# A change to a kernel

A Trainium2 kernel in Tile. Each change is traced through the code before it is run; then its result is given, and at the end why.

## The inputs

From the reference program:

~~~python
D_MODEL = 1024
BATCH = 1
SEQ = 2048
DEPTH = 1
HEAD_DIM = 64
A_HEADS = 6
A_WIDTH = A_HEADS * HEAD_DIM
GMLP_CHUNK = 128
POOL_WINDOWS = (2, 4, 8, 16)
B_GROUPS = len(POOL_WINDOWS)
B_GROUP_DIM = 64
B_WIDTH = B_GROUPS * B_GROUP_DIM
DILATED_CONFIGS = ((128, 1), (512, 4), (2048, 16))
C_HEADS_PER_GROUP = 2
C_GROUPS = len(DILATED_CONFIGS)
C_HEADS = C_GROUPS * C_HEADS_PER_GROUP
C_WIDTH = C_HEADS * HEAD_DIM
C_OUT_WIDTH = C_HEADS_PER_GROUP * HEAD_DIM
MIX_WIDTH = A_WIDTH + B_WIDTH + C_WIDTH
IN_WIDTH = 2 * A_WIDTH + B_WIDTH + 3 * C_WIDTH
OUT_WIDTH = A_WIDTH + B_WIDTH + C_OUT_WIDTH
N_BUCKETS = 32
MAX_DISTANCE = 1024
MEM_LEN = 256
X_HEADS = 4
X_HEAD_DIM = D_MODEL // X_HEADS
D_FF = 128 * ((8 * D_MODEL // 3 + 127) // 128)
CONV_WIDTH = 3
EPS = 1e-6
NEG_INF = -1e30
kernel_name = "hybrid_gmlp_pool_dilated_encoder"
~~~

The reference program's inputs, by name, type and shape:

~~~text
x: float32 [1, 2048, 1024]
mem: float32 [1, 256, 1024]
rel_table: float32 [32, 6]
mem_norm_g: float32 [1024]
norm_mix_g: float32 [1, 1024]
w_in: float32 [1, 1024, 2176]
b_in: float32 [1, 2176]
gmlp_v_g: float32 [1, 6, 64]
gmlp_w_s: float32 [1, 6, 128, 128]
gmlp_b_s: float32 [1, 6, 128]
pool_w: float32 [1, 4, 64, 64]
pool_b: float32 [1, 4, 64]
pool_scale: float32 [1, 256]
w_out: float32 [1, 768, 1024]
b_out: float32 [1, 1024]
norm_mem_g: float32 [1, 1024]
xattn_w_q: float32 [1, 1024, 1024]
xattn_w_kv: float32 [1, 1024, 2048]
xattn_w_o: float32 [1, 1024, 1024]
xattn_b_o: float32 [1, 1024]
norm_ffn_g: float32 [1, 1024]
ffn_w_up: float32 [1, 1024, 5632]
ffn_b_up: float32 [1, 5632]
ffn_conv_w: float32 [1, 3, 5632]
ffn_conv_b: float32 [1, 5632]
ffn_w_down: float32 [1, 2816, 1024]
ffn_b_down: float32 [1, 1024]
final_norm_g: float32 [1024]
~~~

## The kernel

This version passes the check below. Parts that the changes do not touch are left out, as marked.

~~~python
import math
from contextlib import ExitStack
import numpy as np
import concourse.bass as bass
import concourse.tile as tile
from concourse import mybir
from concourse.masks import make_identity
F32 = mybir.dt.float32
F32R = mybir.dt.float32r
I32 = mybir.dt.int32
AF = mybir.ActivationFunctionType
ALU = mybir.AluOpType
AX = mybir.AxisListType
PSUM = bass.MemoryType.PSUM
DRAM = bass.MemoryType.DRAM
P = 128
S = 2048
D = 1024
KD = D // P
NS = S // P
FF = 2816
NF = FF // P
EPS = 1e-6
WARM = 12
PT = ((2, 3, 4, 5, 6, 7), (0, 1, 2, 3, 4, 5, 6, 7), (1, 3, 5))
class Ctx:
    def __init__(self, tc, const):
        self.tc, self.nc = tc, tc.nc
        self.ident = const.tile([P, P], F32, name="ident")
        make_identity(self.nc, self.ident)
        self.ones = const.tile([P, P], F32, name="ones")
        self.nc.vector.memset(self.ones, 1.0)
        self.nc.scalar.activation(self.ones, self.ones, AF.Copy)
        with tc.tile_pool(name="warm", bufs=1, space=PSUM) as pw:
            pt = pw.tile([P, P], F32, name="pt")
            for _ in range(WARM):
                self.nc.tensor.matmul(pt, self.ones, self.ones, start=True, stop=True)
        self.r3 = const.tile([P, NS], F32, name="r3")
    def pools(self, es):
        def pool(name, bufs, **k):
            if k.get("space") != DRAM:
                k["reuse_waits"] = "tile"
            return es.enter_context(self.tc.tile_pool(name=name, bufs=bufs, **k))
        return pool
    def rsqrt(self, pool, ss, n, width, tag):
        nc = self.nc
        v = pool.tile([P, n], F32, name="rs_v", tag="rs_v" + tag)
        y = pool.tile([P, n], F32, name="rs_y", tag="rs_y" + tag)
        c = pool.tile([P, n], F32, name="rs_c", tag="rs_c" + tag)
# ... lines 50 to 52 left out
        for _ in range(3):
# ... lines 54 to 57 left out
    def rows_of(self, pool, psum, sq, n, out, scale):
        nc = self.nc
        pt = psum.tile([P, 2 * n], F32, name="pr", tag="pt")
        for j in range(n):
            nc.tensor.matmul(pt[:, 2 * j:2 * j + 2], sq[:, j * P:(j + 1) * P], self.ones[:, :2], start=True, stop=True)
        ss = pool.tile([P, n], F32, name="ssx", tag="ssx")
        nc.vector.tensor_copy(ss, pt.rearrange("p (n t) -> p n t", t=2)[:, :, 0])
        r = self.rsqrt(pool, ss, n, D, "x")
        nc.vector.tensor_scalar(out, r, scale, None, op0=ALU.mult)
    def spread(self, pool, pt, r):
        nc = self.nc
        for j in range(r.shape[1]):
            dg = pool.tile([P, P], F32, name="diag", tag="diag", bufs=2)
            nc.vector.tensor_scalar(dg, self.ident, r[:, j:j + 1], 1.0, op0=ALU.mult, op1=ALU.mult)
            nc.tensor.matmul(pt[:, j * P:(j + 1) * P], self.ones, dg, start=True, stop=True)
    def split_w(self, pool, src, hi_tag, name, n, hi_eng="pool", lo_eng="dve"):
        nc = self.nc
        hi = pool.tile([P, n], F32R, name=name + "h", tag=hi_tag + "h")
        lo = pool.tile([P, n], F32R, name=name + "l", tag=hi_tag + "l")
        if hi_eng == "pool":
            nc.gpsimd.tensor_scalar(hi, src, 1.0, 1.0, op0=ALU.mult, op1=ALU.mult)
        else:
            nc.scalar.activation(hi, src, AF.Copy)
        eng = nc.vector if lo_eng == "dve" else nc.gpsimd
        eng.tensor_tensor(lo, src, hi.bitcast(F32), op=ALU.subtract)
        return hi, lo
    def turn(self, out, src, rows=range(4)):
        pre = (slice(None),) * (len(src.shape) - 2)
        for a in rows:
            for b in range(4):
                ra, rb = slice(32 * a, 32 * a + 32), slice(32 * b, 32 * b + 32)
                self.nc.vector.transpose(out[(rb, *pre, ra)], src[(ra, *pre, rb)])
    def mm3(self, out, a, b, start, stop):
        mm = self.nc.tensor.matmul
        mm(out, a[0], b[0], start=start, stop=False)
        mm(out, a[0], b[1], start=False, stop=False)
        mm(out, a[1], b[0], start=False, stop=stop)
def ffn(cx, x2, w_up, b_up, conv, w_down, b_down, gn, g_fin, out):
    tc, nc = cx.tc, cx.nc
    H = S // 2
    with ExitStack() as es:
# ... lines 99 to 113 left out
        vec = cx.late.tile([P, 5, 2 * NF], F32, name="vec")
        nc.sync.dma_start(vec[:, 0:1], b_up)
        nc.sync.dma_start(vec[:, 1:5], conv)
        gk = cx.late.tile([P, 3, KD], F32, name="gk")
        for i, t in enumerate((gn, b_down, g_fin)):
            nc.sync.dma_start(gk[:, i], t)
        eps = one.tile([P, 1], F32, name="eps")
        nc.gpsimd.memset(eps, EPS)
        carry = one.tile([P, 2 * NF, 4], F32, name="carry")
        cols = {0: [(0, 342), (342, 342), (684, 342)], 1: [(1026, 342), (1368, 340), (1708, 340)]}
        last = [None]
        def load_w(pl, tag, src):
            st = stp.tile([P, D], F32, name="st", tag="st")
            last[0] = nc.sync.dma_start(st, src)
            return cx.split_w(pl, st, tag, tag, D)
        def prep_cols(ti, start, n):
            if start < H:
                rb = cx.rb[:, start:start + n]
            else:
                s0, s1 = start // P, (start + n + P - 1) // P
                rt = xq.tile([P, 342], F32, name="rt", tag="x", bufs=4)
                pt = pst.tile([P, 512], F32, name="pt", tag="pt")
# ... lines 136 to 138 left out
            hi = hp.tile([P, KD, 342], F32R, name="hth", tag=f"ht{ti}h")
            lo = hp.tile([P, KD, 342], F32R, name="htl", tag=f"ht{ti}l")
            for k in range(KD):
                pl, tag = (tp, "t") if start >= H and k % 2 else (xq, "x")
                xt = pl.tile([P, 342], F32, name="xt", tag=tag)
# ... lines 144 to 149 left out
        def up_tile(half, f, hts):
            wups.append(wups.pop(0))
            wh, wl = load_w(wups[-1], "wu", w_up[f])
            u = up.tile([P, H + 4], F32, name="u", tag="u")
# ... lines 154 to 159 left out
            for i, (c0, n) in enumerate(cols[half]):
# ... lines 161 to 163 left out
                pu = psu.tile([P, 512], F32, name="pu", tag="pu")
# ... lines 165 to 172 left out
            for i in range(2):
                b = i * 512
                t = tp.tile([P, 512], F32, name="t", tag="t")
# ... lines 176 to 181 left out
        def act_tile(half, f, hts, pl=actp, tag="a"):
# ... lines 183 to 186 left out
            ah = pl.tile([P, H], F32R, name="ah", tag=tag + "h")
            al = pl.tile([P, H], F32R, name="al", tag=tag + "l")
# ... lines 189 to 194 left out
        def down(acc, acts, wds, order):
            for d, c0, n in order:
                dl = slice(d * P, (d + 1) * P)
                sl = slice(c0, c0 + n)
                pd = psd.tile([P, 512], F32, name="pd", tag="pd")
                for j, (a, w) in enumerate(zip(acts, wds)):
                    cx.mm3(pd[:, :n], (w[0][:, dl], w[1][:, dl]), (a[0][:, sl], a[1][:, sl]), j == 0, j == len(acts) - 1)
                nc.vector.tensor_tensor(acc[:, d, sl], acc[:, d, sl], pd[:, :n], op=ALU.add)
        def load_acc(half):
            acc = accp.tile([P, KD, H], F32, name="acc", tag="acc")
            for d in range(KD):
                nc.sync.dma_start(acc[:, d], x2[d * P:(d + 1) * P, half * H:(half + 1) * H])
                nc.scalar.activation(acc[:, d], acc[:, d], AF.Identity, bias=gk[:, 1, d:d + 1])
            return acc
        def final(half, acc, c0, n, pool_tiles):
            cs = slice(c0, c0 + n)
            def work():
                if n <= 256:
                    return xq.tile([P, 256], F32, name="fw", tag="x")[:, :n]
                return tp.tile([P, 512], F32, name="fw", tag="t")[:, :n]
            apart = n <= 256
            sq = tp.tile([P, 512], F32, name="sq", tag="sq", bufs=1)[:, :n]
# ... lines 217 to 222 left out
            pr = pst.tile([P, 512], F32, name="pr", tag="pt")
# ... lines 224 to 229 left out
            r = sm.tile([P, m], F32, name="fr", tag="fr")
            v = sm.tile([P, m], F32, name="fv", tag="fv")
# ... lines 232 to 237 left out
            rb = (psu if half else pst).tile([P, 512], F32, name="rb", tag="pu" if half else "pt")[:, :n]
# ... lines 239 to 254 left out
        for half in range(2):
# ... lines 256 to 276 left out
            else:
                for t, (c0, n) in enumerate(((0, 512), (512, 256), (768, 256))):
                    down(acc, *pend, [(d, c0, n) for d in range(KD)])
                    final(half, acc, c0, n, PT[t])
DIL = (1, 4, 16)
WB = 384
SB = 2
ZB = 7
def mix_in(cx, x_t, gn, w_t, b_t, w_a, b_a, v_g, w_s, b_s, rel, onehot, mrow, tt, pw, pb, psc, edge, invw, zt, yt):
    tc, nc = cx.tc, cx.nc
    AH = 6
    AW = 384
    with ExitStack() as es:
# ... lines 290 to 295 left out
        wtp = pool("a_wt", 2)
        evp = pool("a_ev", 2)
        sm = pool("a_s", 2)
        pp = pool("a_pp", 1)
        stp = pool("a_st", 2)
        pst = pool("a_pst", 2, space=PSUM, side="right")
        ps = pool("a_ps", 5, space=PSUM)
        psp = pool("a_psp", 1, space=PSUM)
        dr = pool("a_dr", 1, space=DRAM)
        gk = one.tile([P, KD], F32, name="gk")
        nc.sync.dma_start(gk, gn)
        def load_w(pl, tag, src, n=D, **k):
            st = stp.tile([P, D], F32, name="st", tag="st")
            nc.sync.dma_start(st[:, :n], src)
            return cx.split_w(pl, st[:, :n], tag, tag, n, **k)
        def load_x(c):
            cs = slice(c * 512, (c + 1) * 512)
            xs = hp.tile([P, KD, 512], F32, name="xs", tag="hth") if c == 0 else None
            hi = hp.tile([P, KD, 512], F32R, name="hth", tag="hth")
            lo = hp.tile([P, KD, 512], F32R, name="htl", tag="htl")
            for k in range(KD):
                xt = xp.tile([P, 512], F32, name="xt", tag="xt") if c else xs[:, k]
                nc.sync.dma_start(xt, x_t[k * P:(k + 1) * P, cs])
                nc.scalar.activation(hi[:, k], xt, AF.Copy, scale=gk[:, k:k + 1])
                nc.vector.scalar_tensor_tensor(lo[:, k], xt, gk[:, k:k + 1], hi[:, k].bitcast(F32),
                                               op0=ALU.mult, op1=ALU.subtract)
                if c:
                    add_square(k, xt)
            return (hi, lo), xs
        sq = sqp.tile([P, 512], F32, name="sq")
        def add_square(k, xt):
            if k == 0:
                nc.scalar.activation(sq, xt, AF.Square)
            else:
                nc.scalar.activation(xt, xt, AF.Square)
                nc.gpsimd.tensor_tensor(sq, sq, xt, op=ALU.add)
        def stats():
            r = sm.tile([P, 4], F32, name="r4", tag="r4")
            cx.rows_of(sm, pst, sq, 4, r, 1.0)
            pt = pst.tile([P, 512], F32, name="pt", tag="pt")
            cx.spread(sm, pt, r)
            rb = hp.tile([P, 512], F32, name="rb", tag="rb")
            nc.scalar.activation(rb, pt, AF.Copy)
            return r, rb
        def t_block(b, ht, w=None):
            wh, wl = w or load_w(wtp, "wt", w_t[b])
            pz = ps.tile([P, 512], F32, name="pz", tag="pz")
            for k in range(KD):
                sl = slice(k * P, (k + 1) * P)
                cx.mm3(pz, (wh[:, sl], wl[:, sl]), (ht[0][:, k], ht[1][:, k]), k == 0, k == KD - 1)
            return pz
        def t_out(c, b, pz, rb):
            d = DIL[(b - 2) % 3] if b >= 2 else 1
            n = 512 // d
            zr = evp.tile([P, 512], F32, name="zr", tag="zr")
            nc.vector.tensor_tensor(zr, pz, rb, op=ALU.mult)
            z = evp.tile([P, d, n], F32, name="zt", tag="zt")
            nc.scalar.activation(z, zr.rearrange("p (l r) -> p r l", r=d), AF.Identity, bias=bt[:, b:b + 1])
            nc.scalar.dma_start(zt[b].rearrange("p (r l) -> p r l", r=d)[:, :, c * n:(c + 1) * n], z)
        def za(c, ht, r):
            u = vp.tile([P, 4, AH, 64], F32, name="u", tag="u")
            v = vp.tile([P, 4, AH, 64], F32, name="v", tag="v")
            for j in range(4):
                for i, t in ((1, v), (0, u)):
                    pz = ps.tile([P, 512], F32, name="pz", tag="pz")
                    for k in range(KD):
                        sl = slice(j * P, (j + 1) * P)
                        cx.mm3(pz[:, :AW], (ht[0][:, k, sl], ht[1][:, k, sl]),
                               tuple(w[:, k % 2, :] for w in wa[i][k // 2]), k == 0, k == KD - 1)
                    tj = t[:, j].rearrange("p h e -> p (h e)")
                    nc.vector.scalar_tensor_tensor(tj, pz[:, :AW], r[:, j:j + 1], ba[:, i * AW:(i + 1) * AW],
                                                   op0=ALU.mult, op1=ALU.add)
                    nc.scalar.activation(tj, tj, AF.Gelu_apprx_tanh)
            sq = vp.tile([P, 4, AH, 64], F32, name="vsq", tag="vl")
            nc.scalar.activation(sq, v, AF.Square)
            ss = sm.tile([P, 4, AH], F32, name="vss", tag="vss")
            nc.vector.tensor_reduce(ss, sq, axis=AX.X, op=ALU.add)
            r = cx.rsqrt(sm, ss.rearrange("p n h -> p (n h)"), 4 * AH, 64, "v")
            r4 = r.rearrange("p (n h) -> p n h", n=4)
            nc.vector.tensor_tensor(v, v, r4.unsqueeze(3).to_broadcast([P, 4, AH, 64]), op=ALU.mult)
            nc.vector.tensor_tensor(v, v, vg.rearrange("p (h e) -> p h e", h=AH).unsqueeze(1)
                                    .to_broadcast([P, 4, AH, 64]), op=ALU.mult)
            vh = vp.tile([P, 4, AH, 64], F32R, name="vh", tag="vh")
            vl = vp.tile([P, 4, AH, 64], F32R, name="vl", tag="vl")
            nc.scalar.activation(vh, v, AF.Copy)
            nc.vector.tensor_tensor(vl, v, vh.bitcast(F32), op=ALU.subtract)
            return u, vh, vl
        def gate(c, u, vh, vl):
            for h in range(AH):
                pg = pst.tile([P, 512], F32, name="pt", tag="pt")
                p4 = pg[:, :256].rearrange("p (n e) -> p n e", n=4)
                sl = slice(h * P, (h + 1) * P)
                cx.mm3(p4, (ws[0][:, sl], ws[1][:, sl]), (vh[:, :, h], vl[:, :, h]), True, True)
                nc.vector.scalar_tensor_tensor(u[:, :, h], p4, bs[:, h:h + 1], u[:, :, h], op0=ALU.add, op1=ALU.mult)
            y = vp.tile([P, 3, 512], F32, name="yt", tag="v")
            def turn(i):
                cx.turn(y.rearrange("p i (j s) -> p j i s", j=4),
                        u.rearrange("p j h e -> p j (h e)").rearrange("p j (i c) -> p j i c", i=3), (i,))
                if i == 3:
                    for i in range(3):
                        nc.scalar.dma_start(yt[i][:, c * 512:(c + 1) * 512], y[:, i])
            return turn
        def pool_params(i):
            bw = pp.tile([P, P], F32, name="bw", tag="bw")
            nc.gpsimd.memset(bw, 0.0)
            for a in range(2):
                nc.sync.dma_start(bw[a * 64:(a + 1) * 64, a * 64:(a + 1) * 64], pw[2 * i + a])
            w = cx.split_w(pp, bw, f"pw{i}", f"pw{i}", P)
            vec = pp.tile([P, 20], F32, name=f"pvec{i}")
            nc.sync.dma_start(vec[:, 0:1], pb[:, i:i + 1])
            nc.sync.dma_start(vec[:, 1:2], psc[:, i:i + 1])
            nc.sync.dma_start(vec[:, 2:3], invw[:, i:i + 1])
            nc.sync.dma_start(vec[:, 4:20], edge[:, i, :])
            return w, vec
        PN, M = 256, 8
        def pooling(i, c):
# ... lines 412 to 414 left out
            z = pp.tile([P, n], F32, name="z", tag="pz")
# ... lines 416 to 423 left out
            for step in range(2 + 2 * i):
# ... lines 425 to 427 left out
                dst = pp.tile([P, n], F32, name=f"s{step % 2}", tag=f"ps{step % 2}")
# ... lines 429 to 441 left out
        def pooled(c, parts):
            pt = psp.tile([P, 512], F32, name="pp", tag="pp")
            c0 = c * PN
            for i, hl in enumerate(parts):
                cx.mm3(pt[:, i * PN:(i + 1) * PN], pparams[i][0], hl, True, True)
            for i, hl in enumerate(parts):
                vec = pparams[i][1]
                yo = pp.tile([P, PN], F32, name="yo", tag=f"ps{i}")
                nc.vector.tensor_scalar(yo, pt[:, i * PN:(i + 1) * PN], vec[:, 0:1], vec[:, 1:2], op0=ALU.add, op1=ALU.mult)
                nc.scalar.dma_start(yt[3 + i][:, c0:c0 + PN], yo)
        wa = [[], []]
        def load_wa(i, q):
            wa[i].append(tuple(t.rearrange("p (k c) -> p k c", k=2)
                               for t in load_w(one, f"wa{i}{q}", w_a[i, :, q * 768:(q + 1) * 768], 768)))
        def bias_rows():
            rt = sm.tile([32, 6], F32, name="rt", bufs=1)
            nc.sync.dma_start(rt, rel)
            for g in range(3):
                oh = evp.tile([32, WB], F32, name="oh", tag="zt")
                nc.sync.dma_start(oh, onehot[g])
                pr = pst.tile([2, WB], F32, name="pr", tag="pt")
                nc.tensor.matmul(pr, rt[:, 2 * g:2 * g + 2], oh, start=True, stop=True)
                mr = evp.tile([2, WB], F32, name="mr", tag="zt")
                nc.sync.dma_start(mr, mrow.to_broadcast([2, WB]))
                nc.vector.tensor_tensor(mr, pr, mr, op=ALU.add)
                rd = dr.tile([2, WB], F32, name=f"rd{g}")
                nc.scalar.dma_start(rd, mr)
                for a in range(2):
                    nc.scalar.dma_start(tt[g, a, :P * WB].rearrange("(q w) -> q w", w=WB),
                                        rd[a:a + 1, :].to_broadcast([P, WB]))
        def load_gmlp():
            ba = one.tile([P, 2 * AW], F32, name="ba")
            nc.sync.dma_start(ba, b_a.to_broadcast([P, 2 * AW]))
            for i in (1, 0):
                for q in range(4):
                    load_wa(i, q)
            vg = one.tile([P, AW], F32, name="vg")
            nc.sync.dma_start(vg, v_g.to_broadcast([P, AW]))
            bs = one.tile([P, AH], F32, name="bs")
            nc.sync.dma_start(bs, b_s)
            return ba, vg, bs, load_w(one, "ws", w_s, AH * P)
        todo, ready, held, turns = [], [], [], []
        w0 = load_w(wtp, "wt", w_t[0])
        ht, xs = load_x(0)
        bt = pp.tile([P, 11], F32, name="bt")
        nc.sync.dma_start(bt, b_t)
        st = None
        for c in range(4):
            g = nxt = None
            for b, blk in enumerate((0, 1, 4, 7, 10, 3, 6, 9, 2, 5, 8)):
                if b == (ZB if c == 0 else 0):
                    if c == 0:
                        ba, vg, bs, ws = load_gmlp()
                    g = za(c, ht, st[0])
                pz = t_block(blk, ht, w0 if c == b == 0 else None)
                held.append((c, blk, pz))
                if c == 0 and b == SB:
                    for k in range(KD):
                        add_square(k, xs[:, k])
                    st = stats()
                if st:
                    for a in held:
                        t_out(*a, st[1])
                    held = []
                if b == 4 and c < 3:
                    nxt = load_x(c + 1)
                if b == (ZB + 2 if c == 0 else 2):
                    f = gate(c, *g)
                    turns = [(f, i) for i in range(4)]
                for _ in range(2 if c == 0 else 1):
                    if turns:
                        f, i = turns.pop(0)
                        f(i)
# ... lines 515 to 529 left out
            if nxt:
                ht, _ = nxt
                st = stats()
MJ = 1
UJ = (3, 3, 1)
KV_AT = (1, 1, 1, 1, 0, 1, 1, 1, 1, 0, 0, 0)
def mixer(cx, zt, yt, tt, mem, mem_t, gm, w_kv, w_qt, w_o, gx, a_d, vo_d, open_proj):
    tc, nc = cx.tc, cx.nc
    with ExitStack() as es:
        ek = ExitStack()
        pool = cx.pools(ek)
        st = pool("m_st", 3, side="right")
        kwp = pool("m_kw", 3, side="right")
        memp = pool("m_mem", 1, side="right")
# ... lines 544 to 546 left out
        stg = pool("m_stg", 1)
# ... lines 548 to 555 left out
        dr = pool("m_dr", 1, space=DRAM)
        psl = pool("m_psl", 2, space=PSUM)
        psp = pool("m_psp", 2, space=PSUM)
        pso = pool("m_pso", 2, space=PSUM)
        og = {g: dr.tile([S, 132], F32, name=f"og{g}") for g in (1, 2)}
        def mask_tiles(g):
            one_kt = DIL[g] == 16
            W, off = (P, 192) if one_kt else (2 * P, 128)
            mid = midp.tile([P, 2, 256], F32, name="mid", tag="mid")
# ... lines 565 to 570 left out
            if not one_kt:
                for i, sl in ((0, slice(0, 64)), (2, slice(192, 256))):
                    m = one.tile([P, 2, 256], F32, name="mk", tag=f"mk{i}")
# ... lines 574 to 577 left out
        def unit(g, u, masks):
            d = DIL[g]
            L = S // d
            pad = 0 if d == 16 else 64
            n = 512 + 2 * pad
            c0 = 512 * u
            z0 = pad if (g == 1 or u == 0) else 0
            z1 = n - pad if (g == 1 or u == 3) else n
            def stage(b, pd, dup, tag):
                w = 512 + 2 * pd
                y0, y1 = (z0, z1) if pd else (0, w)
                t = stg.tile([P, 2 if dup else 1, w], F32, name="stage", tag=tag)
                for lo, hi in ((0, y0), (y1, w)):
                    if lo < hi:
                        nc.vector.memset(t[:, :, lo:hi], 0.0)
                cs = slice(c0 - pd + y0, c0 - pd + y1)
                if dup:
                    for i in range(2):
                        nc.sync.dma_start(t[i * 64:(i + 1) * 64, :, y0:y1],
                                          zt[b, :, cs].rearrange("(a e) c -> e a c", a=2))
                else:
                    nc.sync.dma_start(t[:, 0, y0:y1], zt[b, :, cs])
                return t
            s = stage(5 + g, pad, True, "sk")
            kh = un[u % 2].tile([P, 2, n], F32R, name="kh", tag="kh")
            kl = un[u % 2].tile([P, 2, n], F32R, name="kl", tag="kl")
            nc.scalar.activation(kh, s, AF.Copy)
            nc.vector.tensor_tensor(kl, s, kh.bitcast(F32), op=ALU.subtract)
            s = stage(2 + g, 0, True, "sq")
            q = un[u % 2].tile([P, 2, 512], F32R, name="q", tag="q")
            nc.scalar.activation(q, s, AF.Copy, scale=0.125)
            nc.vector.scalar_tensor_tensor(q[64:P], s[64:P], 0.125, q[64:P].bitcast(F32),
                                           op0=ALU.mult, op1=ALU.subtract)
            s = stage(8 + g, pad, False, "sv")
            nt = n // P
            v = un[u % 2].tile([P, nt, 2, 2, 64], F32R, name="v", tag="v")
            for i0 in range(0, nt, 4):
                m = min(4, nt - i0)
                pt = psp.tile([P, 4, P], F32, name="pv", tag="pt")
                for i in range(m):
                    nc.tensor.transpose(pt[:, i], s[:, 0, (i0 + i) * P:(i0 + i + 1) * P], cx.ident)
                vh, vl = (v[:, i0:i0 + m, :, j] for j in range(2))
                p4 = pt[:, :m].rearrange("p t (a e) -> p t a e", a=2)
                nc.scalar.activation(vh, p4, AF.Copy)
                nc.vector.tensor_tensor(vl, p4, vh.bitcast(F32), op=ALU.subtract)
            def block(i, oe):
                pl = psl.tile([P, 2, 256], F32, name="pl", tag="pl")
                if g == 2:
                    parts = [(slice((2 * i + j) * P, (2 * i + j + 1) * P),) * 2 + (slice(j * P, (j + 1) * P), j)
                             for j in range(2)]
                    mk = masks[1]
                else:
                    parts = [(slice(i * P, (i + 1) * P), slice(i * P, (i + 2) * P), slice(0, 256), 0)]
                    first, last = (i == 0, i == 3) if g == 1 else (u == 0 and i == 0, u == 3 and i == 3)
                    mk = masks[0 if first else 2 if last else 1]
                for a in range(2):
                    for qs, ks, ws, _ in parts:
                        nc.tensor.matmul(pl[:, a, ws], q[:, a, qs], kh[:, a, ks], start=True, stop=False)
                        nc.tensor.matmul(pl[:, a, ws], q[:, a, qs], kl[:, a, ks], start=False, stop=True)
                lg = lgp.tile([P, 2, 256], F32, name="lg", tag="lg")
                for a in range(2):
                    for _, _, ws, j in parts:
                        nc.vector.tensor_tensor_reduce(out=lg[:, a, ws], in0=pl[:, a, ws], in1=mk[:, a, ws], scale=-1.0,
                                                       scalar=3e38, op0=ALU.add, op1=ALU.min,
                                                       accum_out=oe[:, j, 128 + a:129 + a])
                for a in range(2):
                    for _, _, ws, j in parts:
                        nc.scalar.activation(lg[:, a, ws], lg[:, a, ws], AF.Exp, scale=-1.0,
                                             bias=oe[:, j, 128 + a:129 + a], accum_out=oe[:, j, 130 + a:131 + a])
                pt = psp.tile([P, 4, P], F32, name="pt", tag="pt")
                for a in range(2):
                    for t in range(2):
                        nc.tensor.transpose(pt[:, 2 * a + t], lg[:, a, t * P:(t + 1) * P], cx.ident)
                ph = wk.tile([P, 4, P], F32R, name="ph", tag="ph")
                pl_ = wk.tile([P, 4, P], F32R, name="pl_", tag="pl_")
                nc.scalar.activation(ph, pt, AF.Copy)
                nc.vector.tensor_tensor(pl_, pt, ph.bitcast(F32), op=ALU.subtract)
                m = len(parts)
                po = pso.tile([P, 2, 2, 2, 64], F32, name="po", tag="po")
                for j in range(m):
                    for a in range(2):
                        ts = [j] if g == 2 else [0, 1]
                        for t in ts:
                            vi = 2 * i + t if g == 2 else i + t
                            for p in (ph, pl_):
                                nc.tensor.matmul(po[:, j, a].rearrange("p h e -> p (h e)"), p[:, 2 * a + t],
                                                 v[:, vi, a].rearrange("p h e -> p (h e)"),
                                                 start=t == ts[0] and p is ph, stop=t == ts[-1] and p is pl_)
                o4 = oe[:, :, 0:128].rearrange("p m (a e) -> p m a e", a=2)
                nc.scalar.activation(o4, po[:, :m, :, 0], AF.Copy)
                nc.vector.tensor_tensor(o4, o4, po[:, :m, :, 1], op=ALU.add)
            return block
        def merge(c, e):
            for g in (1, 2):
                nc.sync.dma_start(e[g], og[g][c * 512:(c + 1) * 512, :].rearrange("(n p) c -> p n c", p=P))
            mx = sm.tile([P, 4, 2], F32, name="mx", tag="mx")
            nc.vector.tensor_tensor(mx, e[0][:, :, 128:130], e[1][:, :, 128:130], op=ALU.min)
            nc.vector.tensor_tensor(mx, mx, e[2][:, :, 128:130], op=ALU.min)
            dm = sm.tile([P, 3, 4, 2], F32, name="dm", tag="dm")
# ... lines 677 to 679 left out
            wd = sm.tile([P, 3, 4, 2], F32, name="wd", tag="wd")
# ... lines 681 to 693 left out
            pt = psp.tile([P, 4, P], F32, name="pt", tag="pt")
            for j in range(4):
                nc.tensor.transpose(pt[:, j], e[0][:, j, :128], cx.ident)
            yo = wk.tile([P, 512], F32, name="yo", tag="ev", bufs=2)
            nc.scalar.activation(yo, pt.rearrange("p a e -> p (a e)"), AF.Copy)
            nc.scalar.dma_start(yt[5][c], yo)
        def to_dram(g, u, i, blk):
            m = 2 if g == 2 else 1
            oe = ox.tile([P, m, 132], F32, name="oe", tag="oe", bufs=6)
            blk(i, oe)
            ogv = og[g].rearrange("(l d) c -> d l c", d=DIL[g])
            if g == 2:
                for j in range(2):
                    nc.scalar.dma_start(ogv[4 * u + 2 * i + j], oe[:, j])
            else:
                nc.scalar.dma_start(ogv[u, i * P:(i + 1) * P, :], oe[:, 0])
        def attention():
# ... lines 711 to 714 left out
            for n, (g, u) in enumerate(units):
# ... lines 716 to 718 left out
                if g == 0:
# ... lines 720 to 722 left out
                    e = [ox.tile([P, 4, 132], F32, name=f"e{i}", tag=f"e{i}", bufs=1 if i else 3) for i in range(3)]
# ... lines 724 to 740 left out
        def load_w(src):
            t = st.tile([P, D], F32, name="st", tag="st")
            nc.sync.dma_start(t, src)
            kv_n[0] += 1
            hi, lo = "pool", "pool"
            return cx.split_w(kwp, t, "kw", "kw", D, hi_eng=hi, lo_eng=lo)
        gk = memp.tile([P, KD], F32, name="gk")
        nc.sync.dma_start(gk, gm)
        gq = memp.tile([P, KD], F32, name="gq")
        nc.sync.dma_start(gq, gx)
        ss = memp.tile([P, 2], F32, name="mss")
        for j in range(2):
            mt = st.tile([P, D], F32, name="st", tag="st")
            nc.sync.dma_start(mt, mem[j * P:(j + 1) * P])
            nc.scalar.activation(mt, mt, AF.Square, accum_out=ss[:, j:j + 1])
        rd = dr.tile([1, 256], F32, name="rd")
        nc.sync.dma_start(rd.rearrange("o (j p) -> p (o j)", p=P), cx.rsqrt(memp, ss, 2, D, "m"))
        rb = memp.tile([P, 256], F32, name="rb")
        nc.sync.dma_start(rb, rd.to_broadcast([P, 256]))
        mh = memp.tile([P, KD, 256], F32R, name="mh")
        ml = memp.tile([P, KD, 256], F32R, name="ml")
        for i in range(2):
            mt = st.tile([P, D], F32, name="st", tag="st")
# ... lines 764 to 772 left out
        def kv_step():
            kind, h = kv_todo.pop(0)
            kh = kvp.tile([P, 2, 256], F32R, name="kvh", tag="kvh")
            kl = kvp.tile([P, 2, 256], F32R, name="kvl", tag="kvl")
            for e in range(2):
                wh, wl = load_w(w_kv[kind * 8 + 2 * h + e])
                pt = psk.tile([P, 512], F32, name="pt", tag="pk")
# ... lines 780 to 785 left out
            if kind == 0:
                for dp in range(4):
                    pt = psk.tile([P, 512], F32, name="pt", tag="pk")
# ... lines 789 to 793 left out
                    ev = wk.tile([P, 2, 256], F32, name="ev", tag="ev", bufs=2)
# ... lines 795 to 799 left out
            else:
                for mb in range(2):
                    for hf in range(2):
                        pt = psk.tile([P, 512], F32, name="pt", tag="pk")
# ... lines 804 to 808 left out
                        ev = wk.tile([P, 2, 256], F32, name="ev", tag="ev", bufs=2)
# ... lines 810 to 814 left out
def shape_constants():
    dl = np.arange(WB) - 192
    onehot = np.zeros((3, 32, WB), np.float32)
    for g, d in enumerate(DIL):
        rel = dl * d
        ret = (rel > 0).astype(np.int32) * 16
        n = np.abs(rel)
        large = 8 + (np.log(np.maximum(n, 1) / 8) / math.log(1024 / 8) * 8).astype(np.int32)
        b = ret + np.where(n < 8, n, np.minimum(large, 15))
        onehot[g, b, np.arange(WB)] = (np.abs(dl) <= 64)
    mrow = np.where(np.abs(dl) <= 64, 0.0, -1e30).astype(np.float32)[None]
    edge = np.ones((P, 2, 16), np.float32)
    invw = np.ones((P, 2), np.float32)
    for gi, w in enumerate((2, 4, 8, 16)):
        pos = np.arange(S)
        cnt = np.clip(pos + w // 2, 0, S) - np.clip(pos - w // 2, 0, S)
        rows = slice((gi % 2) * 64, (gi % 2) * 64 + 64)
        edge[rows, gi // 2, :8] = (w / cnt[:8]).astype(np.float32)
        edge[rows, gi // 2, 8:] = (w / cnt[-8:]).astype(np.float32)
        invw[rows, gi // 2] = 1.0 / w
    return onehot, mrow, edge, invw
class OutProj:
    def __init__(self, cx, late, es, eo, x_t, yt, w_out, b_out, x1_d):
        self.cx, self.x_t, self.yt, self.x1_d = cx, x_t, yt, x1_d
        pool = cx.pools(es)
        self.st = pool("c_st", 2, side="right")
# ... lines 841 to 846 left out
        self.ps = [pool("o_ps", 2, space=PSUM, side="right")]
        self.bo = late.tile([P, KD], F32, name="bo")
        cx.nc.sync.dma_start(self.bo, b_out)
        self.w = [self.load_w(wps[i], "wo", w_out[i * P:(i + 1) * P, :], sw) for i in range(6)]
    def load_w(self, pl, tag, src, st=None):
        t = (st or self.st).tile([P, D], F32, name="st", tag="st")
        self.cx.nc.sync.dma_start(t, src)
        return self.cx.split_w(pl, t, tag, tag, D)
    def chunk(self, c, each=None):
        nc = self.cx.nc
        cs = slice(c * 512, (c + 1) * 512)
        y = []
        for i in range(6):
            t = self.op.tile([P, 512], F32, name="y", tag="y", bufs=3)
            nc.sync.dma_start(t, self.yt[5][c] if i == 5 else self.yt[i][:, cs])
            yh = self.yp.tile([P, 512], F32R, name="yh", tag="yh")
            yl = self.yp.tile([P, 512], F32R, name="yl", tag="yl")
# ... lines 864 to 866 left out
        for d in range(KD):
            ds = slice(d * P, (d + 1) * P)
            xt = self.op.tile([P, 512], F32, name="xt", tag="xt")
            nc.sync.dma_start(xt, self.x_t[ds, cs])
            pt = self.ps[d % len(self.ps)].tile([P, 512], F32, name="pt", tag="pt")
# ... lines 872 to 877 left out
def xattn(cx, proj, es, eo, a_d, vo_d, b_o, x1_d, x2_d):
    tc, nc = cx.tc, cx.nc
    N2 = 256
    with es:
# ... lines 882 to 887 left out
        sm, load_w = proj.sm, proj.load_w
        bo2 = cx.late.tile([P, KD], F32, name="bo2")
        nc.sync.dma_start(bo2, b_o)
        am = []
        def load_am(d):
            if d % 2:
                k = len(am)
                am.append(load_w(res, f"am{k}", a_d[k * P:(k + 1) * P, :]))
# ... lines 896 to 901 left out
        pw = pool("c_p", 1, side="right")
        vm = [load_w(rv, f"vm{k}", vo_d[k * P:(k + 1) * P, :]) for k in range(8)]
        ps = pool("c_ps", 2, space=PSUM)
        def load_x(s):
            xt = xp.tile([P, KD, P], F32, name="x1", tag="x1")
            nc.sync.dma_start(xt, x1_d[:, s * P:(s + 1) * P].rearrange("(k p) s -> p k s", p=P))
            hh = hp.tile([P, KD, P], F32R, name="hh", tag="hh")
            hl = hp.tile([P, KD, P], F32R, name="hl", tag="hl")
            nc.scalar.activation(hh, xt, AF.Copy)
            nc.gpsimd.tensor_tensor(hl, xt, hh.bitcast(F32), op=ALU.subtract)
            sq = xp.tile([P, KD, P], F32, name="sx", tag="sx", bufs=1)
            ssq = xp.tile([P, P], F32, name="ssq", tag="ssq")
            nc.scalar.activation(sq, xt, AF.Square)
            nc.vector.tensor_reduce(ssq, sq.rearrange("p k s -> p s k"), axis=AX.X, op=ALU.add)
            return hh, hl, ssq
        def logits(s):
# ... lines 918 to 921 left out
            if s + 1 < NS:
                xs.append(load_x(s + 1))
                rs.append(sm.tile([P, 1], F32, name="r", tag="r"))
            pl = ps.tile([P, 4, 256], F32, name="pl", tag="pl")
# ... lines 926 to 932 left out
            p = pw.tile([P, 4, 256], F32, name="p", tag="p")
            mx = sm.tile([P, 4], F32, name="mx", tag="mx")
            nm = sm.tile([P, 4], F32, name="nm", tag="nm")
            dn = sm.tile([P, 4], F32, name="dn", tag="dn")
            rd = sm.tile([P, 4], F32, name="rd", tag="rd")
# ... lines 938 to 948 left out
        def turn(p):
            pt = pw.tile([P, KD, P], F32, name="pt", tag="pt", bufs=2)
            cx.turn(pt, p.rearrange("p (k m) -> p k m", k=KD))
            return pt
        def parts(pts):
            ph = wk.tile([P, KD, N2], F32R, name="ph", tag="ph", bufs=1)
            pl = wk.tile([P, KD, N2], F32R, name="pl_", tag="pl_", bufs=1)
            for k in range(0, KD, 4):
                for j, pt in enumerate(pts):
                    js = slice(j * P, (j + 1) * P)
                    nc.scalar.activation(ph[:, k:k + 4, js], pt[:, k:k + 4], AF.Copy)
                    nc.vector.tensor_tensor(pl[:, k:k + 4, js], pt[:, k:k + 4], ph[:, k:k + 4, js].bitcast(F32),
                                            op=ALU.subtract)
            return ph, pl
        def pv(q, pt):
            cs = slice(q * N2, (q + 1) * N2)
            sq = wk.tile([P, N2], F32, name="sq", tag="sq", bufs=2)
            for d in range(KD):
                ds = slice(d * P, (d + 1) * P)
                xt = wk.tile([P, N2], F32, name="xr", tag="xr", bufs=4)
                nc.sync.dma_start(xt, x1_d[ds, cs])
                po = psv.tile([P, N2], F32, name="po", tag="po")
                for k in range(KD):
                    cx.mm3(po, (vm[k][0][:, ds], vm[k][1][:, ds]), (pt[0][:, k], pt[1][:, k]), k == 0, k == KD - 1)
                nc.vector.scalar_tensor_tensor(xt, po, bo2[:, d:d + 1], xt, op0=ALU.add, op1=ALU.add)
                nc.scalar.dma_start(x2_d[ds, cs], xt)
                if d == 0:
                    nc.scalar.activation(sq, xt, AF.Square)
                else:
                    s1 = wk.tile([P, N2], F32, name="s1", tag="s1", bufs=1)
                    nc.scalar.activation(s1, xt, AF.Square)
                    nc.gpsimd.tensor_tensor(sq, sq, s1, op=ALU.add)
            return sq
        def stats(q, sq):
            cx.rows_of(sm, pst, sq, 2, cx.r3[:, 2 * q:2 * q + 2], 1.0)
            n = min(S // 2 + 2 - q * N2, N2)
            if n > 0:
                pt = pst.tile([P, N2], F32, name="pt", tag="pt")
                cx.spread(sm, pt, cx.r3[:, 2 * q:2 * q + 2])
                nc.scalar.activation(cx.rb[:, q * N2:q * N2 + n], pt[:, :n], AF.Copy)
        xs, rs = [load_x(0)], [sm.tile([P, 1], F32, name="r", tag="r")]
        nxt = [turn(logits(0)), turn(logits(1))]
        sq = None
        for q in range(NS // 2):
            pp, nxt = nxt, []
            more = q + 1 < NS // 2
            if more:
                p = logits(2 * q + 2)
            pt = parts(pp)
            if more:
                nxt = [turn(p), turn(logits(2 * q + 3))]
            if sq is not None:
                stats(q - 1, sq)
            sq = pv(q, pt)
        stats(q, sq)
def body(tc, x_t, gmix, w_t, b_t, w_a, b_a, v_g, w_s, b_s, rel, oh, mrow, pw, pb, psc, edge, invw, mem, mem_t, gm, w_kv, w_qt,
         w_o, gmem, w_out, b_out, b_o, w_up, b_up, conv, w_down, b_down, gffn, gfin, out):
    with tc.tile_pool(name="const", bufs=1) as const, tc.tile_pool(name="scratch", bufs=1, space=DRAM) as dr:
        cx = Ctx(tc, const)
        tt = dr.tile([3, 2, P * WB + P], F32, name="tt")
        zt = dr.tile([11, P, S], F32, name="zt")
        yt = [dr.tile([P, S], F32, name=f"yt{i}") for i in range(5)]
        yt.append([dr.tile([P, 512], F32, name=f"yt5{c}") for c in range(4)])
        a_d = dr.tile([D, D], F32, name="a_d")
        vo_d = dr.tile([D, D], F32, name="vo_d")
        x1_d = dr.tile([D, S], F32, name="x1_d")
        x2_d = dr.tile([D, S], F32, name="x2_d")
        mix_in(cx, x_t, gmix, w_t, b_t, w_a, b_a, v_g, w_s, b_s, rel, oh, mrow, tt, pw, pb, psc, edge, invw, zt, yt)
        late, es, eo = ExitStack(), ExitStack(), ExitStack()
        proj = []
        def open_proj():
            cx.late = late.enter_context(tc.tile_pool(name="late", bufs=1, side="right", reuse_waits="tile"))
            cx.rb = cx.late.tile([P, S // 2 + 2], F32, name="rb")
            proj.append(OutProj(cx, cx.late, es, eo, x_t, yt, w_out, b_out, x1_d))
            return proj[0].chunk
        mixer(cx, zt, yt, tt, mem, mem_t, gm, w_kv, w_qt, w_o, gmem, a_d, vo_d, open_proj)
        with late:
            xattn(cx, proj[0], es, eo, a_d, vo_d, b_o, x1_d, x2_d)
            ffn(cx, x2_d, w_up, b_up, conv, w_down, b_down, gffn, gfin, out)
def _layout(i):
    col = lambda v: v.reshape(-1, P).T
    blk = lambda w: w.reshape(KD, P, -1, P).transpose(2, 1, 0, 3).reshape(-1, P, D)
    w_in, b_in = i["w_in"][0], i["b_in"][0]
    onehot, mrow, edge, invw = shape_constants()
    f = dict(
        x_t=i["x"][0].T, gmix=col(i["norm_mix_g"][0]),
        w_t=blk(w_in[:, 768:]), b_t=col(b_in[768:]),
        w_a=w_in[:, :768].reshape(KD, P, 2, 384).transpose(2, 1, 0, 3).reshape(2, P, KD * 384), b_a=b_in[None, :768],
        v_g=i["gmlp_v_g"].reshape(1, 384), w_s=i["gmlp_w_s"][0].transpose(2, 0, 1).reshape(P, 768),
        b_s=i["gmlp_b_s"][0].T,
        rel=i["rel_table"], oh=onehot, mrow=mrow,
        pw=i["pool_w"][0], pb=i["pool_b"].reshape(2, P).T, psc=i["pool_scale"].reshape(2, P).T,
        edge=edge, invw=invw,
        mem=i["mem"][0], mem_t=i["mem"][0].T, gm=col(i["mem_norm_g"]), w_kv=blk(i["xattn_w_kv"][0]), w_qt=i["xattn_w_q"][0].T,
        w_o=i["xattn_w_o"][0], gmem=col(i["norm_mem_g"][0]),
        w_out=i["w_out"][0], b_out=col(i["b_out"][0]), b_o=col(i["xattn_b_o"][0]),
        w_up=blk(i["ffn_w_up"][0]), b_up=i["ffn_b_up"][0].reshape(1, 2 * NF, P).transpose(2, 0, 1),
# ... lines 1046 to 1050 left out
def kernel(**inputs):
# ... lines 1052 to 1055 left out
    for name, a in _layout({k: np.asarray(v) for k, v in inputs.items()}).items():
        a = np.ascontiguousarray(a)
        arrays[f"in_{name}_dram"] = a
        args.append(nc.dram_tensor(f"in_{name}_dram", a.shape, mybir.dt.from_np(a.dtype), kind="ExternalInput").ap())
    args.append(nc.dram_tensor("out_0_dram", (1, D, S), F32, kind="ExternalOutput").ap()[0])
# ... lines 1061 to 1065 left out
~~~

## The check

Each version is built for the chip and then run in the instruction-level simulator with its race detector on. The run must end, and the outputs must be finite and agree with the reference within bounds. A version can fail by a data race, a semaphore race, a deadlock, NaN or inf, wrong values, a read of memory that it has not written, or a refusal by the build. The simulator fills memory that was never written with NaN and refuses most reads of bytes that still belong to an earlier tile. Tile gives a tile its slot at its first write; tiles of one tag take their slots in the order in which the code first writes them, while other ready work may be reordered; a deadlock over slots is found when the kernel is built. The race detector takes semaphore waits and drains, with what follows from them, as order. Queue order serves between TensorE's matmuls and transposes, except in the row-tile case below; on another engine it does not order a compute instruction's write after an earlier compute instruction's read, whatever the distance. It also counts as data races, when nothing orders them, two engines on one PSUM bank and 32-partition quadrant, reads included; two matmuls from different row tiles of one tiling mode into one bank and quadrant; and two Pool instructions in which different Q7 cores both read or both write the same 16 partitions, the cores being counted from each operand's start partition. A wait on an engine's compute instruction covers its earlier compute instructions. Most reads of SBUF or PSUM bytes last written under another tensor's name are refused, padding included.

## Change 1, to the kernel above

~~~diff
--- before.py
+++ after.py
@@ -79,7 +79,7 @@
         else:
             nc.scalar.activation(hi, src, AF.Copy)
         eng = nc.vector if lo_eng == "dve" else nc.gpsimd
-        eng.tensor_tensor(lo, src, hi.bitcast(F32), op=ALU.subtract)
+        self.split = eng.tensor_tensor(lo, src, hi.bitcast(F32), op=ALU.subtract)
         return hi, lo
     def turn(self, out, src, rows=range(4)):
         pre = (slice(None),) * (len(src.shape) - 2)
@@ -281,8 +281,9 @@
 DIL = (1, 4, 16)
 WB = 384
 SB = 2
-ZB = 7
-def mix_in(cx, x_t, gn, w_t, b_t, w_a, b_a, v_g, w_s, b_s, rel, onehot, mrow, tt, pw, pb, psc, edge, invw, zt, yt):
+ZB = 5
+TB = 5
+def mix_in(cx, x_t, gn, w_t, b_t, w_v, b_v, w_a, b_a, v_g, w_s, b_s, rel, onehot, mrow, tt, pw, pb, psc, edge, invw, zt, vt, yt):
     tc, nc = cx.tc, cx.nc
     AH = 6
     AW = 384
@@ -352,6 +353,21 @@
             z = evp.tile([P, d, n], F32, name="zt", tag="zt")
             nc.scalar.activation(z, zr.rearrange("p (l r) -> p r l", r=d), AF.Identity, bias=bt[:, b:b + 1])
             nc.scalar.dma_start(zt[b].rearrange("p (r l) -> p r l", r=d)[:, :, c * n:(c + 1) * n], z)
+        def v_rows(c, ht, r):
+            bv = evp.tile([P, 512], F32, name="bv", tag="zt")
+            nc.sync.dma_start(bv[:, :AW], b_v.to_broadcast([P, AW]))
+            pz = [ps.tile([P, 512], F32, name="pz", tag="pz") for _ in range(4)]
+            for q in range(4):
+                w = [t.rearrange("p (k c) -> p k c", k=2) for t in load_w(wtp, "wt", w_v[:, q * 768:(q + 1) * 768], 768)]
+                for j in range(4):
+                    sl = slice(j * P, (j + 1) * P)
+                    for k in (2 * q, 2 * q + 1):
+                        cx.mm3(pz[j][:, :AW], (ht[0][:, k, sl], ht[1][:, k, sl]), tuple(t[:, k % 2] for t in w),
+                               k == 0, k == KD - 1)
+            for j in range(4):
+                z = evp.tile([P, 512], F32, name="zv", tag="zr")
+                nc.vector.scalar_tensor_tensor(z[:, :AW], pz[j][:, :AW], r[:, j:j + 1], bv[:, :AW], op0=ALU.mult, op1=ALU.add)
+                nc.scalar.dma_start(vt[c * 512 + j * P:c * 512 + (j + 1) * P, :], z[:, :AW])
         def za(c, ht, r):
             u = vp.tile([P, 4, AH, 64], F32, name="u", tag="u")
             v = vp.tile([P, 4, AH, 64], F32, name="v", tag="v")
@@ -483,18 +499,20 @@
         todo, ready, held, turns = [], [], [], []
         w0 = load_w(wtp, "wt", w_t[0])
         ht, xs = load_x(0)
-        bt = pp.tile([P, 11], F32, name="bt")
+        bt = pp.tile([P, 8], F32, name="bt")
         nc.sync.dma_start(bt, b_t)
         st = None
         for c in range(4):
             g = nxt = None
-            for b, blk in enumerate((0, 1, 4, 7, 10, 3, 6, 9, 2, 5, 8)):
+            for b, blk in enumerate((0, 1, 4, 7, None, 3, 6, 2, 5)):
                 if b == (ZB if c == 0 else 0):
                     if c == 0:
                         ba, vg, bs, ws = load_gmlp()
                     g = za(c, ht, st[0])
-                pz = t_block(blk, ht, w0 if c == b == 0 else None)
-                held.append((c, blk, pz))
+                if blk is None:
+                    v_rows(c, ht, st[0])
+                else:
+                    held.append((c, blk, t_block(blk, ht, w0 if c == b == 0 else None)))
                 if c == 0 and b == SB:
                     for k in range(KD):
                         add_square(k, xs[:, k])
@@ -508,10 +526,11 @@
                 if b == (ZB + 2 if c == 0 else 2):
                     f = gate(c, *g)
                     turns = [(f, i) for i in range(4)]
-                for _ in range(2 if c == 0 else 1):
+                for _ in range(2 if c == 0 else b >= TB):
                     if turns:
                         f, i = turns.pop(0)
-                        f(i)
+                        with tc.issue_after(cx.split.ins):
+                            f(i)
                 if b == 6 and c == 1:
                     bias_rows()
                 if c == 0 and b == 6:
@@ -533,7 +552,7 @@
 MJ = 1
 UJ = (3, 3, 1)
 KV_AT = (1, 1, 1, 1, 0, 1, 1, 1, 1, 0, 0, 0)
-def mixer(cx, zt, yt, tt, mem, mem_t, gm, w_kv, w_qt, w_o, gx, a_d, vo_d, open_proj):
+def mixer(cx, zt, vt, yt, tt, mem, mem_t, gm, w_kv, w_qt, w_o, gx, a_d, vo_d, open_proj):
     tc, nc = cx.tc, cx.nc
     with ExitStack() as es:
         ek = ExitStack()
@@ -583,43 +602,46 @@
             c0 = 512 * u
             z0 = pad if (g == 1 or u == 0) else 0
             z1 = n - pad if (g == 1 or u == 3) else n
-            def stage(b, pd, dup, tag):
+            def stage(b, pd, tag):
                 w = 512 + 2 * pd
                 y0, y1 = (z0, z1) if pd else (0, w)
-                t = stg.tile([P, 2 if dup else 1, w], F32, name="stage", tag=tag)
+                t = stg.tile([P, 2, w], F32, name="stage", tag=tag)
                 for lo, hi in ((0, y0), (y1, w)):
                     if lo < hi:
                         nc.vector.memset(t[:, :, lo:hi], 0.0)
-                cs = slice(c0 - pd + y0, c0 - pd + y1)
-                if dup:
-                    for i in range(2):
-                        nc.sync.dma_start(t[i * 64:(i + 1) * 64, :, y0:y1],
-                                          zt[b, :, cs].rearrange("(a e) c -> e a c", a=2))
-                else:
-                    nc.sync.dma_start(t[:, 0, y0:y1], zt[b, :, cs])
+                for i in range(2):
+                    nc.sync.dma_start(t[i * 64:(i + 1) * 64, :, y0:y1],
+                                      zt[b, :, c0 - pd + y0:c0 - pd + y1].rearrange("(a e) c -> e a c", a=2))
                 return t
-            s = stage(5 + g, pad, True, "sk")
+            s = stage(5 + g, pad, "sk")
             kh = un[u % 2].tile([P, 2, n], F32R, name="kh", tag="kh")
             kl = un[u % 2].tile([P, 2, n], F32R, name="kl", tag="kl")
             nc.scalar.activation(kh, s, AF.Copy)
             nc.vector.tensor_tensor(kl, s, kh.bitcast(F32), op=ALU.subtract)
-            s = stage(2 + g, 0, True, "sq")
+            s = stage(2 + g, 0, "sq")
             q = un[u % 2].tile([P, 2, 512], F32R, name="q", tag="q")
             nc.scalar.activation(q, s, AF.Copy, scale=0.125)
             nc.vector.scalar_tensor_tensor(q[64:P], s[64:P], 0.125, q[64:P].bitcast(F32),
                                            op0=ALU.mult, op1=ALU.subtract)
-            s = stage(8 + g, pad, False, "sv")
             nt = n // P
+            s = stg.tile([P, nt, P], F32, name="stage", tag="sv")
+            rows = vt[:, g * P:(g + 1) * P].rearrange("(l r) c -> r l c", r=d)
+            if g == 2:
+                nc.sync.dma_start(s, rows[4 * u:4 * u + 4].rearrange("r l c -> l r c"))
+            else:
+                rows, k0 = rows[u if g == 1 else 0], (0 if g == 1 else c0) - pad
+                t0, t1 = int(z0 > 0), nt - (z1 < n)
+                if t0:
+                    nc.vector.memset(s[:64, 0], 0.0)
+                    nc.sync.dma_start(s[64:, 0], rows[:64])
+                if t1 < nt:
+                    nc.vector.memset(s[64:, t1], 0.0)
+                    nc.sync.dma_start(s[:64, t1], rows[L - 64:])
+                nc.sync.dma_start(s[:, t0:t1], rows[k0 + t0 * P:k0 + t1 * P].rearrange("(t p) c -> p t c", p=P))
             v = un[u % 2].tile([P, nt, 2, 2, 64], F32R, name="v", tag="v")
-            for i0 in range(0, nt, 4):
-                m = min(4, nt - i0)
-                pt = psp.tile([P, 4, P], F32, name="pv", tag="pt")
-                for i in range(m):
-                    nc.tensor.transpose(pt[:, i], s[:, 0, (i0 + i) * P:(i0 + i + 1) * P], cx.ident)
-                vh, vl = (v[:, i0:i0 + m, :, j] for j in range(2))
-                p4 = pt[:, :m].rearrange("p t (a e) -> p t a e", a=2)
-                nc.scalar.activation(vh, p4, AF.Copy)
-                nc.vector.tensor_tensor(vl, p4, vh.bitcast(F32), op=ALU.subtract)
+            s4 = s.rearrange("p t (a e) -> p t a e", a=2)
+            nc.scalar.activation(v[:, :, :, 0], s4, AF.Copy)
+            nc.vector.tensor_tensor(v[:, :, :, 1], s4, v[:, :, :, 0].bitcast(F32), op=ALU.subtract)
             def block(i, oe):
                 pl = psl.tile([P, 2, 256], F32, name="pl", tag="pl")
                 if g == 2:
@@ -1001,19 +1023,20 @@
                 stats(q - 1, sq)
             sq = pv(q, pt)
         stats(q, sq)
-def body(tc, x_t, gmix, w_t, b_t, w_a, b_a, v_g, w_s, b_s, rel, oh, mrow, pw, pb, psc, edge, invw, mem, mem_t, gm, w_kv, w_qt,
+def body(tc, x_t, gmix, w_t, b_t, w_v, b_v, w_a, b_a, v_g, w_s, b_s, rel, oh, mrow, pw, pb, psc, edge, invw, mem, mem_t, gm, w_kv, w_qt,
          w_o, gmem, w_out, b_out, b_o, w_up, b_up, conv, w_down, b_down, gffn, gfin, out):
     with tc.tile_pool(name="const", bufs=1) as const, tc.tile_pool(name="scratch", bufs=1, space=DRAM) as dr:
         cx = Ctx(tc, const)
         tt = dr.tile([3, 2, P * WB + P], F32, name="tt")
-        zt = dr.tile([11, P, S], F32, name="zt")
+        zt = dr.tile([8, P, S], F32, name="zt")
+        vt = dr.tile([S, 384], F32, name="vt")
         yt = [dr.tile([P, S], F32, name=f"yt{i}") for i in range(5)]
         yt.append([dr.tile([P, 512], F32, name=f"yt5{c}") for c in range(4)])
         a_d = dr.tile([D, D], F32, name="a_d")
         vo_d = dr.tile([D, D], F32, name="vo_d")
         x1_d = dr.tile([D, S], F32, name="x1_d")
         x2_d = dr.tile([D, S], F32, name="x2_d")
-        mix_in(cx, x_t, gmix, w_t, b_t, w_a, b_a, v_g, w_s, b_s, rel, oh, mrow, tt, pw, pb, psc, edge, invw, zt, yt)
+        mix_in(cx, x_t, gmix, w_t, b_t, w_v, b_v, w_a, b_a, v_g, w_s, b_s, rel, oh, mrow, tt, pw, pb, psc, edge, invw, zt, vt, yt)
         late, es, eo = ExitStack(), ExitStack(), ExitStack()
         proj = []
         def open_proj():
@@ -1021,7 +1044,7 @@
             cx.rb = cx.late.tile([P, S // 2 + 2], F32, name="rb")
             proj.append(OutProj(cx, cx.late, es, eo, x_t, yt, w_out, b_out, x1_d))
             return proj[0].chunk
-        mixer(cx, zt, yt, tt, mem, mem_t, gm, w_kv, w_qt, w_o, gmem, a_d, vo_d, open_proj)
+        mixer(cx, zt, vt, yt, tt, mem, mem_t, gm, w_kv, w_qt, w_o, gmem, a_d, vo_d, open_proj)
         with late:
             xattn(cx, proj[0], es, eo, a_d, vo_d, b_o, x1_d, x2_d)
             ffn(cx, x2_d, w_up, b_up, conv, w_down, b_down, gffn, gfin, out)
@@ -1032,7 +1055,8 @@
     onehot, mrow, edge, invw = shape_constants()
     f = dict(
         x_t=i["x"][0].T, gmix=col(i["norm_mix_g"][0]),
-        w_t=blk(w_in[:, 768:]), b_t=col(b_in[768:]),
+        w_t=blk(w_in[:, 768:1792]), b_t=col(b_in[768:1792]),
+        w_v=w_in[:, 1792:].reshape(KD, P, 384).transpose(1, 0, 2).reshape(P, KD * 384), b_v=b_in[None, 1792:],
         w_a=w_in[:, :768].reshape(KD, P, 2, 384).transpose(2, 1, 0, 3).reshape(2, P, KD * 384), b_a=b_in[None, :768],
         v_g=i["gmlp_v_g"].reshape(1, 384), w_s=i["gmlp_w_s"][0].transpose(2, 0, 1).reshape(P, 768),
         b_s=i["gmlp_b_s"][0].T,
~~~

### Trace

**Step 1. The hunks in order.**
- `split_w` stores its last subtract in `self.split`.
- `ZB` goes from 7 to 5, `TB = 5` is added, and `mix_in` takes `w_v, b_v, vt`.
- `v_rows` is new. It uses four `pz` PSUM tiles, tags `wt` and `st`, `bv` under tag `zt`, `zv` under tag `zr`, and writes `vt`.
- `bt` shrinks to 8 columns. The block loop has 9 entries, with `None` at b=4.
- For c>0 the turns move to b>=5, and all turns sit inside `tc.issue_after(cx.split.ins)`.
- `mixer` loses the PE transposes of V and loads V rows from `vt` into tag `sv`.
- `body` and `_layout` get `zt` [8,P,S], `vt` [S,384], `w_v` and `b_v`.

**Step 2. Hunk 1, issue_after.** Could the edge point forward or to another engine? In `mix_in` the visible split calls keep `lo_eng="dve"`, so `cx.split` is a VectorE subtract. At c=0, b=7 the latest visible split is that of block 2's weights, traced by `t_block` earlier in the same iteration. For c>0, b=5 it is block 3's. The turns come later in program order and their transposes are on VectorE, so each edge goes backward in trace order. The scalar-queue DMAs of `yt` get no edge. The split waits for a `wt` slot, whose release depends on the matmuls of two loads before, also earlier than the turn. No cycle closes.

**Step 3. Do all turns run?** At c=0, `za` is at b=5 and `gate` at b=7. Two turns run at b=7 and two at b=8, the last index. At c=1..3, `za` is at b=0 and `gate` at b=2. `range(b >= TB)` is `range(True)`, one trip, at b=5,6,7,8: four turns. The fourth (`i == 3`) issues the `yt` stores. `y` (tag `v`) is therefore first written before the next chunk's `za` writes its `v`, so the slot order follows the code order.

**Step 4. `v_rows` PSUM.** Are four open accumulators too many for `ps`, with 5 slots? At c=0, `held` collects b=0,1,2 and is flushed at b=2; b=3 is flushed at once. So at b=4 every earlier `pz` already has its `t_out` traced. The first writes of pz[0..3] come in order in q=0, and they need only slots whose readers were traced before. Each tile is 384 fp32 = 1536 bytes, in its own bank. The PSUM page's warning about `first_mm` clearing a whole bank does not bite, because the four groups share no bank. `start` is true only at k=0 (q=0), `stop` only at k=7 (q=3). The last mm3 product carries `stop`. This closes.

**Step 5. `v_rows` SBUF slots.** The weights come through `wt`, two slots sized for 1024; a 768-wide tile fits. Load q=2 needs q=0's matmuls for all four j, which need only q=0's weights and the four banks. `bv` is one `zt` tile of two, written in [:, :384] and read in [:, :AW], never past column 383. The `zv` tiles write and read [:, :AW] only. `bv` stays live only until the fourth evacuation, and no other `zt` tile is traced within that span. No wait loops.

**Step 6. `v_rows` values.** `w_v` is w_in[:,1792:], [1024,384], laid out as [p, k*384+c]; columns q*768.. hold k=2q and 2q+1, and `t[:, k % 2]` picks the right one. Column offsets: 768 + 256 (B) + 384 (Q) + 384 (K) = 1792, so the V split is right. Stationary `ht[:, k, sl]` is [128,128], moving is [128,384], the same form as `za`. The result is scaled by `r[:, j]`, token statistic for rows j*128.., then `bv` is added; `st` exists from b=2 on. One VectorE input is in PSUM, and `bv` is in SBUF. `vt` rows c*512+j*128.. get all 384 columns: 4×4×128 = 2048 rows, complete.

**Step 7. Block list.** 0,1,4,7,3,6,2,5 covers 0..7 once. `t_out` uses bt[:, b] with b<=7 and `zt` of 8, and `DIL[(b-2)%3]` still fits Q 2..4 and K 5..7. Visible `mixer` reads are `2+g` and `5+g`, at most 7. The pooling drive between the loop lines is left out, so whether it tests b at 9 or 10 cannot be said from the print.

**Step 8. Does moving `za` before other c=0 work break a read?** At c=0, b=5 `za` follows `load_x(1)` at b=4, but `ht` is rebound only after the loop, so it reads chunk 0. `load_gmlp` is in the same branch just before. `ws` and `bs` are ready by `gate` at b=7.

**Step 9. V rows, g=2.** d=16, pad=0, nt=4. Token = l*16+r; `rows` is [16,128,128]. For u, rows 4u..4u+3 go to s[l, t], t=r-4u. The old column was r*128+l, transposed by 128-blocks, which gives the same arrangement. All four t are filled.

**Step 10. V rows, g=0.** n=640, nt=5.
- u=0: k0=-64, t0=1, t1=5. s[:64,0] is zeroed, s[64:,0]=rows[0:64], and s[:,1:5] comes from rows 64..575. No negative index arises.
- u=1: k0=448, t0=0, t1=5, rows 448..1087.
- u=3: k0=1472, t1=4, rows 1472..1983; s[:64,4]=rows 1984..2047, and s[64:,4] is zeroed.

Every byte of `s` is written before the copy reads all of it.

**Step 11. V rows, g=1.** L=512, `rows[u]`, k0=-64, t0=1, t1=4: rows 64..447 fill t=1..3, rows 0..63 and 448..511 fill the halves. This matches the old columns 512u...512u+511 of `zt`. The source steps 4*384 elements in DRAM. The partition dimension leads on the SBUF side, as the Trainium skill's DMA page requires, and the last dim is 128 contiguous floats.

**Step 12. The V split.** `v[:, :, :, 0]` is [P,nt,2,64], `s4` the same. ScalarE rounds to F32R, then VectorE subtracts, with both inputs in SBUF starting at partition 0, so the different-quadrant hang on the Vector page is not met. `block` reads `v[:, vi, a]` with vi up to 4 for g<2 (i+t=4) and 3 for g=2; both exist. All three `stage` calls use the new signature. The `sv` tile is 2560 bytes at most, as before.

**Step 13. Plumbing.** The `_layout` order w_t, b_t, w_v, b_v, w_a, b_a equals the `body` order, and the `mix_in` and `mixer` calls match their signatures. `vt` is one Tile DRAM tile, so the sync-queue reads wait for the scalar-queue stores through Tile's tracking.

**Step 14. Weighing.** No fault was followed to a failure. The riskiest new access is the `vt` read with its halo at sequence ends, closed by the `t0`/`t1` branches of `s[64:, 0]` and `s[:64, t1]`. What remains open is the left-out pooling schedule and whether `.ins` exists on the returned instruction. The forecast is a pass.

Verdict before the run: it passes the check (chance of passing: 80 in 100).

### Result

The version passed the check.

## Why change 1 passed

A near version produced NaN or inf:

~~~text
NonfiniteError: yt0_89 has 65536 nan elements, 100%
~~~

From that version to this one:

~~~diff
--- before.py
+++ after.py
@@ -282,5 +282,5 @@
 WB = 384
 SB = 2
-ZB = 6
+ZB = 5
 TB = 5
 def mix_in(cx, x_t, gn, w_t, b_t, w_v, b_v, w_a, b_a, v_g, w_s, b_s, rel, onehot, mrow, tt, pw, pb, psc, edge, invw, zt, vt, yt):
~~~

The easiest break was the drain of `turns` in chunk 0. `gate` is traced at b == ZB + 2, and that trip and each later one pop `range(2 if c == 0 else b >= TB)` turns. The loop now has nine entries, so b ends at 8. With `ZB = 5` the gate falls at b=7: two turns there and two at b=8, and the turn with `i == 3` issues the three `yt` stores.

The near version has `ZB = 6`. Its gate falls at b=8, so only turns 0 and 1 run. In chunk 1 nothing is popped below b=5, and at b=2 `turns = [(f, i) for i in range(4)]` discards the two left over. By the code, the first 512 columns of `yt[0]`, `yt[1]` and `yt[2]` are then not stored.

The message fits: 65536 = 128 × 512, one chunk of `yt0`, all NaN, the fill for unwritten memory. The reader is likely the load in `OutProj.chunk`, which the message does not name.

The kernel before was safe with eleven entries: gate at b=9, turns at b=9 and b=10. The deciding rule is in the code: ZB + 2 must leave two trips. The message confirms it.

On a chip. No chip run of this version is shown, and a pass in the simulator leaves that open.

The trace in hindsight. Step 3 decided it: "Two turns run at b=7 and two at b=8, the last index", which is the exact count the near version misses.

Step 12 is false in "All three `stage` calls use the new signature": two calls remain, for K and Q, since the V call was removed. Step 4 is false in "Each tile is 384 fp32 = 1536 bytes": each `pz` tile is `[P, 512]`, 2048 bytes or one whole bank, of which `[:, :AW]` uses 1536 bytes; its conclusion that the four groups share no bank stands.

Step 14 ranks the `vt` halo as the riskiest access; the near run shows the turn count breaking instead, though step 3 had closed it. The pass settles its doubts about `.ins` and, for the simulator, step 7's left-out pooling schedule. Step 12's upper index 3 for g=2 leans on the left-out `attention`.

To carry over. When a change shortens a loop that drains a queued list by index, count the trips left after the list is filled, and check whether the next pass overwrites leftovers before popping them.
